# A change to a kernel

A Trainium2 kernel in Tile for eight cores. Each change is traced through the code before it is run; then its result is given, and at the end why.

## The inputs

From the reference program:

~~~python
D_MODEL = 2048
BATCH = 1
SEQ = 256
DEPTH = 1
GLA_HEADS = 4
GLA_DK = D_MODEL // (2 * GLA_HEADS)
GLA_DV = D_MODEL // GLA_HEADS
GLA_RANK = 16
GLA_TAU = 16.0
GLA_CHUNK = 64
FOX_HEADS = 8
FOX_DH = 128
FOX_BLOCK = 128
D_FF = 5632
CONV_W = 3
PLE_DIM = 256
LN_EPS = 1e-5
RMS_EPS = 1e-6
ALPHA = (2 * DEPTH) ** 0.25
BETA = (8 * DEPTH) ** -0.25
GLA_QK = GLA_HEADS * GLA_DK
GLA_V = GLA_HEADS * GLA_DV
FOX_W = FOX_HEADS * FOX_DH
SPLITS = (GLA_QK, GLA_QK, GLA_V, GLA_V, GLA_RANK,
          FOX_W, FOX_W, FOX_W, FOX_HEADS,
          D_MODEL, D_MODEL)
N_IN = sum(SPLITS)
kernel_name = "hybrid_gla_fox_gated_merge_deepnorm"
_drawn_inputs = setup_float32
def setup_float32(seed: int = 0) -> dict:
    key = jax.random.key(0)
    ks = jax.random.split(key, 24)
    f32 = jnp.float32
    def nrm(k, shape, scale):
        return jax.random.normal(k, shape, f32) * scale
    L = DEPTH
    return {
        "x": nrm(ks[0], (BATCH, SEQ, D_MODEL), 1.0),
        "p": nrm(ks[1], (DEPTH, BATCH, SEQ, PLE_DIM), 1.0),
        "w_in": nrm(ks[2], (L, D_MODEL, N_IN), D_MODEL ** -0.5),
        "w_gla_lr": nrm(ks[3], (L, GLA_RANK, GLA_QK), GLA_RANK ** -0.5),
        "b_gla_lr": nrm(ks[4], (L, GLA_QK), 0.1),
        "gla_norm_g": 1.0 + nrm(ks[5], (L, GLA_DV), 0.02),
        "b_forget": jax.random.uniform(ks[6], (L, FOX_HEADS), f32, 1.0, 5.0),
        "w_branch_gla": nrm(ks[7], (L, GLA_V, D_MODEL), GLA_V ** -0.5),
        "w_branch_fox": nrm(ks[8], (L, FOX_W, D_MODEL), FOX_W ** -0.5),
        "w_out": nrm(ks[9], (L, D_MODEL, D_MODEL), BETA * D_MODEL ** -0.5),
        "ln1_g": 1.0 + nrm(ks[10], (L, D_MODEL), 0.02),
        "ln1_b": nrm(ks[11], (L, D_MODEL), 0.02),
        "w_gate": nrm(ks[12], (L, D_MODEL, D_FF), D_MODEL ** -0.5),
        "w_up": nrm(ks[13], (L, D_MODEL, D_FF), D_MODEL ** -0.5),
        "conv_w": nrm(ks[14], (L, CONV_W, D_FF), CONV_W ** -0.5),
        "conv_b": nrm(ks[15], (L, D_FF), 0.02),
        "w_down": nrm(ks[16], (L, D_FF, D_MODEL), BETA * D_FF ** -0.5),
        "ln2_g": 1.0 + nrm(ks[17], (L, D_MODEL), 0.02),
        "ln2_b": nrm(ks[18], (L, D_MODEL), 0.02),
        "w_ple_gate": nrm(ks[19], (L, D_MODEL, D_MODEL), D_MODEL ** -0.5),
        "w_ple_proj": nrm(ks[20], (L, PLE_DIM, D_MODEL), BETA * PLE_DIM ** -0.5),
    }
def setup_float32(seed=0):
    import zlib
    import numpy as np
    out = dict(_drawn_inputs(seed))
    spreads = {}
    factors = {'w_gla_lr': 3.426,
     'b_gla_lr': 8.0,
     'gla_norm_g': 8.0,
     'ln1_g': 2.847,
     'ln1_b': 2.868,
     'conv_b': 8.0,
     'ln2_g': 2.95,
     'ln2_b': 2.962}
    for name, (base, spread) in spreads.items():
        noise = np.random.default_rng([zlib.crc32(name.encode()), seed]).standard_normal(out[name].shape)
        drawn = base * np.exp(spread * noise) if base else spread * noise
        out[name] = __import__('jax').numpy.asarray(drawn.astype(out[name].dtype))
    for name, factor in factors.items():
        out[name] = (out[name] * factor).astype(out[name].dtype)
    return out
def setup_inputs():
    return {k: jnp.asarray(v).astype(jnp.bfloat16) for k, v in setup_float32(0).items()}
~~~

## The kernel

This version passes the check below. Parts that the changes do not touch are left out, as marked.

~~~python
import ml_dtypes
import numpy as np
from concourse import mybir, bass
from concourse.replica_groups import get_hbm_peer
BF = mybir.dt.bfloat16
F32 = mybir.dt.float32
ACTF = mybir.ActivationFunctionType
OP = mybir.AluOpType
ALPHA = 2.0 ** 0.25
LN_EPS = 1e-5
WIN = 720 * 1024
WIN2 = 400 * 1024
WIN3 = 600 * 1024
ALL8 = ("core_a", "core_b", "hbm")
def input_shard_spec():
    last8 = (None, None, ALL8)
    vec8 = (None, ALL8)
    return {
        "w_gla_lr": (None, None, ("core_a", "core_b")),
        "b_gla_lr": (None, ("core_a", "core_b")),
        "gla_norm_g": (None, "hbm"),
        "w_branch_gla": last8,
        "w_branch_fox": last8,
        "w_out": last8,
        "ln1_g": vec8,
        "ln1_b": vec8,
        "w_gate": last8,
        "w_up": last8,
        "conv_w": last8,
        "conv_b": vec8,
        "w_down": last8,
        "w_ple_gate": last8,
        "w_ple_proj": last8,
    }
def kernel(tc, ins, outs):
    nc = tc.nc
    PE, V, S, G, SP = nc.tensor, nc.vector, nc.scalar, nc.gpsimd, nc.sync
    groups = [list(range(8))]
    eye = np.eye(128, dtype=np.float32)
    tri = np.triu(np.ones((128, 128), np.float32))
    low = np.where(tri.T > 0, 0.0, -1e30).astype(np.float32)
    cst_np = np.concatenate([eye, tri, low], axis=1)
    pair_np = np.zeros((8, 8, 128), np.float32)
    for k in range(8):
        for r in range(8):
            pair_np[k, r, :] = float(k // 2 == r // 2)
    oh_d = nc.inline_tensor(np.tile(np.eye(8, dtype=np.float32), (8, 1)), "oh_np")
    cst_d = nc.inline_tensor(cst_np.astype(ml_dtypes.bfloat16), "cst_np")
    pair_d = nc.inline_tensor(pair_np.reshape(8, 1024), "pair_np")
    fs_d = nc.inline_tensor(np.tile(np.array([[128.0 ** -0.5, 1.0]], np.float32), (128, 1)), "fs_np")
    w_in = ins["w_in"][0]
    with tc.sbuf_pool(name="sb", bufs=1) as sb, tc.sbuf_pool(name="ar", bufs=1) as ar, \
            tc.psum_pool(name="ps", bufs=1) as pp, tc.manual_schedule():
        def T(name, shape, dt=BF, bufs=None):
            return sb.tile(shape, dt, name=name, tag=name, bufs=bufs)
        regions = {}
        for nm, b in (("VF", 12288), ("Q", 8192), ("K", 8192), ("F", 8192), ("GR", 8192), ("MA", 8192), ("MB", 8192),
                      ("XR", 8192), ("XT", 8192), ("G1", 28672), ("G2", 16384)):
            regions[nm] = [sum(v[1] for v in regions.values()), b, 0]
        def A(where, name, shape, dt=BF, new=False):
            base, size, used = regions[where]
            if new:
                used = 0
            n = int(np.prod(shape[1:])) * (2 if dt == BF else 4)
            n = (n + 31) // 32 * 32
            assert used + n <= size, (where, name, used, n, size)
            regions[where][2] = used + n
            return ar.tile(shape, dt, name=name, offset=base + used, tag=f"ar_{name}")
        ring4 = ["acc0", "acc1", "acc2", "acc3"]
        ring6 = ["acc3", "acc0", "acc1", "acc2", "tp", "tp"]
        ring = [ring4, 0]
        def acc():
            tag = ring[0][ring[1] % len(ring[0])]
            ring[1] += 1
            return pp.tile([128, 512], F32, name="acc", tag=tag, bufs=2 if tag == "tp" else 1)
        def sm():
            return pp.tile([128, 512], F32, name="sm", tag="sm", bufs=2)
        def tpb():
            return pp.tile([128, 1024], BF, name="tpb", tag="tp", bufs=2)
        CH = (64, 192, 320, 0, 448, 576)
        def xs(X):
            return slice(X * 128, (X + 1) * 128)
        H = range(2)
        SS8 = [T(f"SS8{X}", [8, 256]) for X in H]
        OF = [T(f"OF{X}", [128, 8, 128]) for X in H]
        OG = [T(f"OG{X}", [128, 8, 2, 128]) for X in H]
        MG = [T(f"MG{X}", [128, 8, 2, 128]) for X in H]
        XG = [T(f"XG{X}", [128, 8, 2, 128]) for X in H]
        X2G = XG
        LNS = [[T(f"LNS{n}{X}", [8, 256], F32) for X in H] for n in H]
        HG = [[T(f"HG{X}_{j}", [128, 8, 128])[:] for j in range(2 - 2 * X, 6)] for X in H]
        HG[0] = [MG[0][:, 4 * i:4 * i + 4].rearrange("p r c t -> p (r c) t") for i in H] + HG[0]
        RAW = A("K", "RAW", [128, 2, 2, 2, 128], new=True)
        FX = A("K", "FX", [128, 3, 256])
        GL8 = A("K", "GL8", [128, 256])
        FL8 = A("K", "FL8", [64, 256], F32)
        shared = [RAW[:], FX[:], GL8[:], FL8[:]] + [t[:] for l in (SS8, OF, OG, MG, XG) for t in l]
        shared += [t[:] for l in LNS for t in l] + HG[0][2:] + HG[1]
        with tc.collective(replica_groups=groups, shared_outs=shared, sems=46) as cc:
            sems = list(cc.sems)
            def send(dst, src, pat):
                s = sems.pop()
                inc = cc.remote_dma_broadcast_einops(dst, src, remote_sem=s, repeat=pat)
                cc.wait_inc(s, inc, acquire=[dst])
            def pair_send(src, dst):
                s = sems.pop()
                for arm in tc.SwitchCoreId([mybir.EngineType.Pool], n=128):
                    to = get_hbm_peer(arm.pa)
                    cc.remote_dma(dst, src(arm.logical % 2), remote_sem=s, pid=to.peer_pid,
                                  routing_id=to.peer_routing_id, dma_engine_mask=to.peer_dma_mask)
                cc.wait_inc(s, 16, acquire=[dst])
            wz = T("wz", [128, 512])
            V.memset(wz[:], 0.0)
            sync = mybir.DependencyInfo(mybir.DependencyClass.Sync, mybir.DependencyReason.DATA)
            loads = []
            def load(dst, src, after=None, window=None):
                d = SP.dma_start(out=dst, in_=src)
                if after is not None:
                    tc.add_manual_dep(d.ins, after.ins.name, sync, reason="meter")
                elif window:
                    n = 0
                    for e, b in reversed(loads):
                        n += b
                        if n >= window:
                            break
                    prev = [q for q, (o, _) in enumerate(loads) if o is e][0] - 1
                    if prev >= 0:
                        tc.add_manual_dep(d.ins, loads[prev][0].ins.name, sync, reason="meter")
                loads.append((d, int(np.prod(dst.shape)) * 2))
                return d
            def kview(src):
                return src.rearrange("(j p) c -> p j c", p=128)
            def load_k(dst, src, parts=2, **kw):
                n = dst.shape[1] // parts
                for i in range(parts):
                    load(dst[:, i * n:(i + 1) * n], src[:, i * n:(i + 1) * n], **kw)
            cst = T("cst", [128, 384])
            xr = A("XR", "xr", [128, 2, 2048])
            x_in = ins["x"][0]
            def load_x(h):
                for X in H:
                    load(xr[:, X, h * 1024:(h + 1) * 1024], x_in[xs(X), h * 1024:(h + 1) * 1024])
            SP.dma_start(out=cst[:], in_=cst_d[:, :])
            load_x(0)
            apid = S.partition_id()
            vpid = V.partition_id()
            wqa = kview(w_in[:, bass.ds((apid & 1) * 1024 + (apid >> 1) * 256, 256)])
            WQ = A("Q", "WQ", [128, 16, 256])
            for i in H:
                S.dma_start(out=WQ[:, 4 * i:4 * i + 4], in_=wqa[:, 4 * i:4 * i + 4])
            S.preload_act_table_set("natural_log_exp_and_others")
            pid = SP.partition_id()
            pair = pid >> 1
            prow = T("prow", [4, 256])
            WLR = T("WLR", [128, 256])
            BCb = T("BCb", [128, 3])
            fsc = T("fsc", [128, 1], F32)
            oh = T("oh", [64, 1], F32)
            crow = A("G1", "crow", [4, 704])
            sel = T("sel", [8, 128], F32)
            pr = T("pr", [128, 2, 256])
            grow = T("grow", [32, 128])
            g2r = T("g2r", [128, 256])
            b2r = T("b2r", [128, 256])
            WPP = T("WPP", [128, 2, 256])
            def small_loads_0():
                S.dma_start(out=oh[:], in_=oh_d[:, bass.ds(apid, 1)])
                S.dma_start(out=WLR[:], in_=ins["w_gla_lr"][0].unsqueeze(0).to_broadcast([8, 16, 256]))
                S.dma_start(out=BCb[:, 0:2], in_=ins["b_gla_lr"].rearrange("o (d p) -> p (o d)", p=128))
                S.dma_start(out=BCb[:, 2:3], in_=ins["b_forget"][0:1, bass.ds(apid, 1)].partition_broadcast(128))
            def small_loads():
                load(fsc[:], fs_d[:, bass.ds(pid & 1, 1)])
                load(prow[3:4, :], ins["ln2_g"][:, bass.ds(pid * 256, 256)])
                load(sel[:], pair_d[:, bass.ds(pid * 128, 128)])
            def small_loads_1():
                G.dma_start(out=prow[0:1, :], in_=ins["gla_norm_g"][:, :])
                G.dma_start(out=prow[1:2, :], in_=ins["ln1_g"][:, :])
                G.dma_start(out=prow[2:3, :], in_=ins["ln1_b"][:, :])
            def small_loads_3():
                G.dma_start(out=crow[0:3, :], in_=ins["conv_w"][0])
                G.dma_start(out=crow[3:4, :], in_=ins["conv_b"][:, :])
                G.dma_start(out=grow[0:16, :], in_=ins["ln2_g"][0].rearrange("(j p) -> j p", p=128))
                G.dma_start(out=grow[16:32, :], in_=ins["ln2_b"][0].rearrange("(j p) -> j p", p=128))
            def small_loads_2(after):
                load(pr[:], ins["p"][0, 0].rearrange("(t p) c -> p t c", p=128), after=after)
                load(WPP[:], ins["w_ple_proj"][0].rearrange("(j p) c -> p j c", p=128))
            WGF = T("WGF", [128, 2, 40])
            V.memset(WGF[:, :, 16:32], 0.0)
            WV = A("VF", "WV", [128, 16, 256])
            WFV = A("VF", "WFV", [128, 16, 128])
            WF = A("F", "WF", [128, 16, 256])
            WGR = A("GR", "WGR", [128, 16, 256])
            WMA = A("MA", "WMA", [128, 16, 256])
            WMB = A("MB", "WMB", [128, 16, 256])
            wq = kview(w_in[:, bass.ds((pid & 1) * 1024 + pair * 256, 256)])
            lo8, hi8 = slice(0, 8), slice(8, 16)
            load_x(1)
            load(WQ[:, hi8], wq[:, hi8])
            load(WGF[:, :, 0:16], kview(w_in[bass.ds(pid * 256, 256), 6144:6160]))
            load(WGF[:, :, 32:40], kview(w_in[bass.ds(pid * 256, 256), 9232:9240]))
            load_k(WV, kview(w_in[:, bass.ds(pid * 256 + 2048, 256)]))
            idb = cst[:, 0:128]
            U = cst[:, 128:256]
            LOW = cst[:, 256:384]
            ones = T("ones", [128, 128])
            V.memset(ones[:], 1.0)
            onesf = T("onesf", [128, 128], F32)
            V.memset(onesf[:], 1.0)
            epsr = T("epsr", [128, 1], F32)
            V.memset(epsr[:], 1e-6)
            half = T("half", [128, 1], F32)
            V.memset(half[:], -0.5)
            idf = T("idf", [128, 128], F32)
            ninv = T("ninv", [8, 2], F32)
            V.memset(ninv[:, 0:1], -1.0 / 2048)
            V.memset(ninv[:, 1:2], 1.0 / 2048)
            invf = T("invf", [8, 128], F32)
            V.memset(invf[:], 1.0 / 2048)
            KE = [A("G1", f"KE{t}", [128, 2, 8, 128]) for t in H]
            for t in H:
                V.memset(KE[t][:, :, 0:4, 64:128], 0.0)
            AT = [T(f"AT{t}", [128, 128]) for t in range(3)]
            for t in H:
                V.memset(AT[t][:], 0.0)
            selb = T("selb", [8, 128])
            Ui = T("Ui", [128, 128], mybir.dt.int32)
            BC = T("BC", [128, 3], F32)
            GBc = T("GBc", [128, 32])
            PC = T("PC", [128, 2, 4], F32)
            CC = T("CC", [128, 6, 4], F32)
            pT = T("pT", [128, 2, 256])
            xT = A("XT", "xT", [128, 16, 256])
            AX = T("AX", [128, 2, 256], F32)
            def x_transpose(X, h):
                t = tpb()
                for j in range(8):
                    c = (h * 8 + j) * 128
                    PE.transpose(t[:, j * 128:(j + 1) * 128], xr[:, X, c:c + 128], idb)
                o, i = xT[:, h * 8:h * 8 + 8, xs(X)], t[:].rearrange("p (j t) -> p j t", j=8)
                if X and not h:
                    V.tensor_copy(o[:, 0:4], i[:, 0:4])
                    S.copy(o[:, 4:8], i[:, 4:8])
                else:
                    V.tensor_copy(o, i)
            def params_1():
                t = tpb()
                for h in H:
                    PE.transpose(t[:, h * 4:h * 4 + 4], prow[:, xs(h)], cst[0:4, 0:4])
                V.tensor_copy(PC[:], t[:, 0:8].rearrange("p (h c) -> p h c", h=2))
            def params_2():
                t = tpb()
                for j, c in enumerate(CH):
                    n = 64 if j == 3 else 128
                    PE.transpose(t[128 - n:128, j * 4:j * 4 + 4], crow[:, c:c + n], cst[0:4, 0:4])
                PE.transpose(t[:, 32:64], grow[:], cst[0:32, 0:32])
                cc6 = t[:, 0:24].rearrange("p (h c) -> p h c", h=6)
                V.tensor_copy(CC[:, 0:3, :], cc6[:, 0:3])
                V.tensor_copy(CC[:, 4:6, :], cc6[:, 4:6])
                V.tensor_copy(CC[64:128, 3, :], cc6[64:128, 3])
                V.tensor_copy(GBc[:], t[:, 32:64])
            def p_transpose():
                t = tpb()
                for h in H:
                    for X in H:
                        PE.transpose(t[:, (h * 2 + X) * 128:(h * 2 + X + 1) * 128], pr[:, X, xs(h)], idb)
                V.tensor_copy(pT[:], t[:, 0:512].rearrange("p (h t) -> p h t", h=2))
            VV = A("G2", "VV", [128, 2, 256])
            FV = A("G2", "FV", [128, 2, 128])
            NL = [T(f"NL{i}", [128, 2]) for i in H]
            XS = A("K", "XS", [128, 2, 256])
            GP = A("K", "GP", [16, 256])
            FP = A("K", "FP", [40, 256], F32)
            def x_slice():
                return V.tensor_copy(XS[:], xT[:, bass.ds(vpid * 2, 2), :])
# ... lines 275 to 283 left out
            def values(X, w, n, out, hook=None):
                p = acc()
                for k in range(16):
                    if k == 10 and hook:
                        hook()
                    PE.matmul(p[:, 0:n], lhsT=xT[:, k, xs(X)], rhs=w[:, k, :], start=(k == 0), stop=(k == 15))
                S.copy(out[:, X, :], p[:, 0:n])
            B = A("G1", "B", [128, 2, 256], F32)
            la = A("XR", "la", [128, 2, 256], F32, new=True)
            tb = A("XR", "tb", [128, 2, 256], F32)
            EQ = [A("XR", f"EQ{X}", [128, 2, 128], F32) for X in H]
            EX = [A("XR", f"EX{X}", [128, 2, 128], F32) for X in H]
            BX = T("BX", [128, 2, 2], F32)
            KD = [[A("G1", f"KD{d}{h}", [128, 4, 64 * (h + 1)], F32) for h in H] for d in H]
            def decay_u():
                p = sm()
                for d in H:
                    PE.matmul(p[:, d * 256:d * 256 + 256], lhsT=WLR[:, xs(d)], rhs=GL8[:], start=True, stop=True)
                p = p[:].rearrange("p (d t) -> p d t", d=2)
                for d in H:
# ... lines 304 to 308 left out
            def decay_b():
                V.scalar_tensor_tensor(la[:], tb[:], -1.0, la[:], OP.mult, OP.min)
                for d in H:
                    V.tensor_tensor_scan(B[:, d, :], onesf[:, 0:1].to_broadcast([128, 256]), la[:, d, :], 0.0,
                                         OP.mult, OP.add)
                V.tensor_scalar(BX[:, :, 0:1], B[:, :, 127:128], 1.0 / 16, None, OP.mult)
                V.tensor_scalar(BX[:, :, 1:2], B[:, :, 127:128], -1.0 / 16, None, OP.mult)
# ... lines 316 to 326 left out
            def decay_eq(X):
                S.activation(EQ[X][:], EQ[X][:], ACTF.Exp, scale=1.0 / 16)
            def decay_ke(X):
                for d in H:
                    for h in (1, 0):
                        S.activation(KE[X][:, d, h * 4:h * 4 + 4, 0:64 * (h + 1)], KD[d][h][:], ACTF.Exp, scale=1.0 / 16)
            def decay_x(X):
                for d in H:
                    S.activation(EX[X][:, d, :], B[:, d, xs(X)], ACTF.Exp, bias=BX[:, d, X:X + 1],
                                 scale=(2 * X - 1) / 16.0)
            nl = T("nl", [128, 2], F32)
            nt = T("nt", [128, 2], F32)
            def forget_mm():
                p = sm()
                for X in H:
                    PE.matmul(p[:, X:X + 1], lhsT=FL8[:, xs(X)], rhs=oh[:], start=True, stop=True)
                V.tensor_scalar(nl[:], p[:, 0:2], BC[:, 2:3], None, OP.add)
            def forget():
                V.scalar_tensor_tensor(nt[:], nl[:], -1.0, nl[:], OP.mult, OP.min)
                V.tensor_scalar(nl[:], nl[:], -1.0, 0.0, OP.mult, OP.max)
                S.activation(nt[:], nt[:], ACTF.Exp)
                S.activation(nt[:], nt[:], ACTF.Ln, bias=1.0)
            def forget_b():
                V.tensor_tensor(nl[:], nl[:], nt[:], OP.add)
                V.tensor_copy(NL[0][:], nl[:])
                V.tensor_tensor(NL[1][:], nl[:], NL[0][:], OP.subtract)
            def proj(X, ws, name="acc"):
                p = acc()
                for i, (w, c) in enumerate(ws):
                    for k in range(16):
                        PE.matmul(p[:, xs(i)], lhsT=w[:, k, xs(c)], rhs=xT[:, k, xs(X)], start=(k == 0), stop=(k == 15))
                return p
            QT = [A("G1", f"QT{X}", [128, 2, 128]) for X in H]
            QX = A("G1", "QX", [128, 2, 128])
            KX = A("G1", "KX", [128, 2, 128])
            FQ = A("G2", "FQ", [128, 2, 128])
            FK = A("G2", "FK", [128, 2, 128])
            praw = [None, None]
            q_slot, k_slot = vpid & 1, (vpid + 1) & 1
            def raw_mm(ks, ds=H):
                for d in ds:
                    if ks[0] == 0:
                        praw[d] = acc()
                    for k in ks:
                        PE.matmul(praw[d][:, 0:256], lhsT=WQ[:, k, xs(d)], rhs=xT[:, k, :], start=(k == 0), stop=(k == 15))
            def raw_out(d):
                return RAW[:, 0, :, d, :], praw[d][:, 0:256].rearrange("p (x t) -> p x t", x=2)
            def raw_send():
                pair_send(lambda odd: RAW[:, 0], RAW[:, 1])
            def q_post(X):
                for d in H:
                    q = RAW[:, bass.ds(q_slot, 1), X, d, :]
                    o = slice(d, d + 1)
                    V.scalar_tensor_tensor(QT[X][:, o, :], q, 1.0 / 16, EQ[X][:, o, :], OP.mult, OP.mult)
            def k_post(X):
                for d in H:
                    k = RAW[:, bass.ds(k_slot, 1), X, d, :]
                    for h in H:
                        w = 64 * (h + 1)
                        o = KE[X][:, d, h * 4:h * 4 + 4, 0:w]
                        V.tensor_tensor(o, o, k[:, :, 0:w].to_broadcast([128, 4, w]), OP.mult)
            def qk_x():
                for d in H:
                    o = slice(d, d + 1)
                    V.scalar_tensor_tensor(QX[:, o, :], RAW[:, bass.ds(q_slot, 1), 1, d, :], 1.0 / 16, EX[1][:, o, :],
                                           OP.mult, OP.mult)
                    V.tensor_tensor(KX[:, o, :], RAW[:, bass.ds(k_slot, 1), 0, d, :], EX[0][:, o, :], OP.mult)
# ... lines 394 to 401 left out
            def fqk_send():
                pair_send(lambda odd: FX[:, 1 - odd], FX[:, 2])
            def fqk_get():
                V.tensor_copy(FQ[:].rearrange("p (o x) t -> p o (x t)", o=1), FX[:, bass.ds((vpid & 1) * 2, 1)])
                V.tensor_copy(FK[:].rearrange("p (o x) t -> p o (x t)", o=1), FX[:, bass.ds(((vpid + 1) & 1) + 1, 1)])
            def sigmoid(out, src, tmp):
                V.tensor_scalar(tmp, src, -40.0, None, OP.max)
                S.activation(tmp, tmp, ACTF.Exp, scale=-1.0)
                S.activation(tmp, tmp, ACTF.Ln, bias=1.0)
                S.activation(out, tmp, ACTF.Exp, scale=-1.0)
            GS = [A("G2", f"GS{X}", [128, 2, 128], F32) for X in H]
            GO = [A("G2", f"GO{X}", [128, 2, 128], F32) for X in H]
            pgr = [None, None]
            def gate_mm(X, c):
                if c == 0:
                    pgr[X] = acc()
                for k in range(16):
                    PE.matmul(pgr[X][:, xs(c)], lhsT=WGR[:, k, xs(c)], rhs=xT[:, k, xs(X)], start=(k == 0), stop=(k == 15))
            def gate(X):
                p = pgr[X]
                sigmoid(GS[X][:], p[:, 0:256].rearrange("p (c t) -> p c t", c=2), GS[X][:])
            def gate_g(X):
                for c in H:
                    V.scalar_tensor_tensor(GS[X][:, c, :], pgr[X][:, xs(c)], PC[:, c, 0:1], GS[X][:, c, :],
                                           OP.mult, OP.mult)
            def gate_post(X):
                V.tensor_tensor(GO[X][:], GO[X][:], GS[X][:], OP.mult)
            SG = [T(f"SG{X}", [128, 4, 128], F32) for X in H]
            pm_ = [None]
            def merge_gates(X, i, hooks=None, cs=H):
                w = (WMA, WMB)[i]
                if 0 in cs:
                    pm_[0] = acc()
                p = pm_[0]
                for c in cs:
                    for k in range(16):
                        if hooks and (c, k) in hooks:
                            hooks[c, k]()
                        PE.matmul(p[:, xs(c)], lhsT=w[:, k, xs(c)], rhs=xT[:, k, xs(X)], start=(k == 0), stop=(k == 15))
                if 1 not in cs:
                    return
                sg = SG[X][:, 2 * i:2 * i + 2, :]
                sigmoid(sg, p[:, 0:256].rearrange("p (c t) -> p c t", c=2), sg)
            P = A("G2", "P", [128, 2, 256])
            PT = A("G2", "PT", [128, 3, 128])
            mx = T("mx", [128, 2], F32)
            su = T("su", [128, 2], F32)
            FO = T("FO", [128, 2, 128])
            def fox_scores(X):
                w = 128 * (X + 1)
                ps = pp.tile([128, 512], F32, name="ps", tag="tp", bufs=2)
                PE.matmul(ps[:, 0:w], lhsT=FQ[:, X, :], rhs=FK[:].rearrange("p x t -> p (x t)")[:, 0:w], start=True, stop=False)
                for n in NL:
                    b = [n[:, i:i + 1].to_broadcast([128, 128]) for i in H]
                    PE.matmul(ps[:, 0:128], lhsT=b[0], rhs=U, start=False, stop=False)
                    if X == 1:
                        PE.matmul(ps[:, 128:256], lhsT=b[0], rhs=ones[:], start=False, stop=False)
                        PE.matmul(ps[:, 128:256], lhsT=b[1], rhs=U, start=False, stop=False)
                PE.matmul(ps[:, X * 128:w], lhsT=idb, rhs=LOW, start=False, stop=True)
                V.tensor_reduce(mx[:, X:X + 1], ps[:, 0:w], mybir.AxisListType.X, OP.max, negate=True)
                S.activation(P[:, X, 0:w], ps[:, 0:w], ACTF.Exp, bias=mx[:, X:X + 1], accum_out=su[:, X:X + 1])
            def fox_p(X):
                w = 128 * (X + 1)
                V.reciprocal(su[:, X:X + 1], su[:, X:X + 1])
                V.tensor_scalar(P[:, X, 0:w], P[:, X, 0:w], su[:, X:X + 1], None, OP.mult)
            def fox_pt(X):
                t = tpb()
                for s in range(X + 1):
                    PE.transpose(t[:, xs(s)], P[:, X, xs(s)], idb)
                V.tensor_copy(PT[:, X:2 * X + 1, :], t[:, 0:128 * (X + 1)].rearrange("p (i t) -> p i t", i=X + 1))
            fo_ins = []
            def fox_out(X):
                po = sm()
                for s in range(X + 1):
                    PE.matmul(po[:, 0:128], lhsT=FV[:, s, :], rhs=PT[:, X + s, :], start=(s == 0), stop=(s == X))
                fo_ins.append(V.tensor_copy(FO[:, X, :], po[:, 0:128]))
                send(OF[X][:], FO[:, X, :], "R p t -> S p R t")
# ... lines 479 to 489 left out
            def gla_x():
                px = sm()
                for d in H:
                    PE.matmul(px[:, 0:128], lhsT=KX[:, d, :], rhs=QX[:, d, :], start=(d == 0), stop=(d == 1))
                S.copy(AT[2][:], px[:, 0:128])
            def gla_o(X):
                pg = pp.tile([128, 512], F32, name="pg", tag="tp", bufs=2)
                for c in H:
                    if X == 1:
                        PE.matmul(pg[:, xs(c)], lhsT=VV[:, 0, xs(c)], rhs=AT[2][:], start=True, stop=False)
                    PE.matmul(pg[:, xs(c)], lhsT=VV[:, X, xs(c)], rhs=AT[X][:], start=(X == 0), stop=True)
                o = pg[:, 0:256].rearrange("p (c t) -> p c t", c=2)
                S.activation(sq[X][:], o, ACTF.Square)
                V.tensor_copy(GO[X][:], o)
            def gla_ss(X, mid=None):
                pss = sm()
                for c in H:
                    PE.matmul(pss[0:1, 0:128], lhsT=ones[:, 0:1], rhs=sq[X][:, c, :], start=(c == 0), stop=(c == 1))
                if mid:
                    mid()
# ... lines 510 to 512 left out
            def gla_norm_a(X):
                p8 = sm()
                for i in H:
                    PE.matmul(p8[:, 0:128], lhsT=selb[:], rhs=SS8[X][:, xs(i)], start=(i == 0), stop=(i == 1))
                S.activation(rs[X][:], p8[:, 0:128], ACTF.Ln, scale=1.0 / 512, bias=epsr[:, 0:1])
                S.activation(rs[X][:], rs[X][:], ACTF.Exp, scale=-0.5)
            def gla_norm_b(X):
                V.tensor_tensor(OGs[:, X], GO[X][:], rs[X][:].unsqueeze(1).to_broadcast([128, 2, 128]), OP.mult)
                send(OG[X][:], OGs[:, X], "R p c t -> S p R c t")
            def warm(n):
                p = sm()
                for _ in range(n):
                    PE.matmul(p[:], lhsT=wz[:, 0:128], rhs=wz[:], start=True, stop=True)
            first, second = range(8), range(8, 16)
            warm(6)
# ... lines 528 to 541 left out
            wgr = kview(w_in[:, bass.ds(pid * 256 + 4096, 256)])
            load(WGR[:, lo8], wgr[:, lo8], after=gp_ins)
            raw_mm(range(11, 16), (0,))
            V.tensor_copy(*raw_out(0))
# ... lines 546 to 548 left out
            V.tensor_copy(BC[:], BCb[:])
            load(WGR[:, hi8], wgr[:, hi8], after=raw_ins)
            load_k(WF, kview(w_in[:, bass.ds((pid & 1) * 1024 + pair * 256 + 6160, 256)]))
            small_loads()
# ... lines 553 to 555 left out
            WBF = T("WBF", [128, 8, 256])
# ... lines 557 to 595 left out
            fqk(1, range(10, 16))
            fqk_send()
            gla_x()
            values(0, WFV, 128, FV)
            ring[1] += 1
            gla_o(1)
            gate(1)
            values(1, WFV, 128, FV)
            gla_ss(1, fqk_get)
            def fox_0():
                fox_scores(0)
                fox_p(0)
                gla_norm_a(0)
            def fox_01():
                fox_pt(0)
                gate_post(0)
                gla_norm_b(0)
                fox_p(1)
            def fox_1():
                fox_pt(1)
                gate_g(1)
                gate_post(1)
                gla_norm_b(1)
            merge_gates(0, 0, {(0, 13): fox_0}, (0,))
            fox_scores(1)
            merge_gates(0, 0, {(1, 3): fox_01, (1, 6): lambda: gla_norm_a(1), (1, 10): lambda: fox_out(0)}, (1,))
            merge_gates(0, 1, {(0, 7): fox_1, (0, 14): lambda: fox_out(1)})
            params_2()
            V.tensor_scalar(AX[:], xT[:, bass.ds(vpid * 2, 2), :], ALPHA, None, OP.mult)
            WBG = A("XR", "WBG", [128, 16, 256], new=True)
            load_k(WBG, kview(ins["w_branch_gla"][0]), 4, window=WIN2)
            WO = A("Q", "WO", [128, 16, 256], new=True)
            load_k(WO[:, 0:4], kview(ins["w_out"][0])[:, 0:4], 1, window=WIN2)
            load_k(WO[:, 4:16], kview(ins["w_out"][0])[:, 4:16], 3, after=fo_ins[0])
            WGA = []
            def load_gu(i, g, ks, after=None, window=WIN2):
                c, n, m = ((0, 448, 2), (448, 256, 4))[i]
                src = kview(ins[("w_gate", "w_up")[g]][0][:, c:c + n])
                for k in range(ks.start, ks.stop, m):
                    load(WGA[i][:, k:k + m, g * n:(g + 1) * n], src[:, k:k + m], after=after if k == ks.start else None,
                         window=window)
            WGA.append(A("G1", "WG0", [128, 16, 896], new=True))
            load_gu(0, 0, slice(0, 2), after=fo_ins[0])
            WGA.append(A("G2", "WG1", [128, 16, 512], new=True))
            WPL = A("K", "WPL", [128, 16, 256], new=True)
            MS = T("MS", [128, 2, 2, 128])
            t1 = T("t1", [128, 2, 128], F32)
            t2 = T("t2", [128, 2, 128], F32)
            pbf = [None, None]
            def branch(X, c):
                pg = acc()
                for k in range(16):
                    PE.matmul(pg[:, 0:128], lhsT=WBG[:, k, xs(c)], rhs=OG[X][:, k // 2, k % 2, :],
                              start=(k == 0), stop=(k == 15))
                V.tensor_tensor(t1[:, c, :], pg[:, 0:128], SG[X][:, c, :], OP.mult)
                if c == 0:
                    pbf[X] = acc()
                pf = pbf[X][:, xs(c)]
                for r in range(8):
                    PE.matmul(pf, lhsT=WBF[:, r, xs(c)], rhs=OF[X][:, r, :], start=(r == 0), stop=(r == 7))
                V.tensor_tensor(t2[:, c, :], pf, SG[X][:, 2 + c, :], OP.mult)
                last = V.tensor_tensor(MS[:, X, c, :], t1[:, c, :], t2[:, c, :], OP.add)
                send(MG[X][:, :, c, :], MS[:, X, c, :], "R p t -> S p R t")
                return last
            Z = [A("F", f"Z{X}", [128, 2, 128], F32, new=(X == 0)) for X in H]
            ZZ = [A("F", f"ZZ{X}", [128, 2, 2, 128]) for X in H]
            X1 = [A("XT", f"X1{X}", [128, 2, 128], new=(X == 0)) for X in H]
            AXX = [A("F", f"AXX{X}", [128, 2, 128], F32) for X in H]
            AG = [A("XR", f"AG{X}", [128, 2, 128], F32, new=(X == 0)) for X in H]
            BP = A("XR", "BP", [128, 2, 256], F32)
            NM = [T(f"NM{X}", [1, 128]) for X in H]
            nmu = [T(f"nmu{X}", [128, 1]) for X in H]
            PPj = A("F", "PPj", [128, 2, 256], F32)
            srow = A("GR", "srow", [1, 256], new=True)
            BBb = A("GR", "BBb", [128, 256], F32)
            rows = [[A("GR", f"row{n}{X}", [1, 256], F32) for X in H] for n in H]
            pst = [None, None]
            def ln_z(X, c, resid):
                V.tensor_tensor(Z[X][:, c, :], resid, po[X][c][:, 0:128], OP.add)
                S.activation(ZZ[X][:, c, 1, :], Z[X][:, c, :], ACTF.Square)
                V.tensor_copy(ZZ[X][:, c, 0, :], Z[X][:, c, :])
            def ln_stats(n, X, c):
                if c == 0:
                    pst[X] = sm()
                PE.matmul(pst[X][0:1, 0:256], lhsT=ones[:, 0:1], rhs=ZZ[X][:, c].rearrange("p a t -> p (a t)"),
                          start=(c == 0), stop=(c == 1))
                if c == 1:
                    S.copy(rows[n][X][:], pst[X][0:1, 0:256])
                    send(LNS[n][X][:], rows[n][X][:], "R p f -> S (R p) f")
            st2 = [T(f"st2{X}", [128, 8], F32) for X in H]
            def rstd_cols(n, X):
                q = st2[X]
                p = sm()
                PE.matmul(p[:, 0:2], lhsT=LNS[n][X][:, 0:128], rhs=ninv[:], start=True, stop=True)
                PE.matmul(p[:, 2:3], lhsT=LNS[n][X][:, 128:256], rhs=invf[:, 0:1], start=True, stop=True)
                V.tensor_copy(q[:, 0:3], p[:, 0:3])
                V.tensor_scalar(q[:, 3:4], q[:, 1:2], q[:, 0:1], q[:, 2:3], OP.mult, OP.add)
                V.tensor_scalar(q[:, 3:4], q[:, 3:4], 0.0, LN_EPS, OP.max, OP.add)
                G.tensor_tensor(q[:, 4:5], q[:, 3:4], half[:], OP.pow)
            def ln_apply_a(X):
                st = pst[X] = sm()
                PE.matmul(st[:, 0:128], lhsT=invf[:], rhs=LNS[0][X][:, 0:128], start=True, stop=True)
                V.tensor_tensor(Z[X][:], Z[X][:], st[:, 0:128].unsqueeze(1).to_broadcast([128, 2, 128]), OP.subtract)
            def ln_apply_b(X, out, dst):
                st, z = pst[X], Z[X]
                PE.matmul(st[:, 128:256], lhsT=st2[X][:, 4:5].to_broadcast([128, 128]), rhs=idf[:], start=True, stop=True)
                for c in H:
                    V.scalar_tensor_tensor(z[:, c, :], z[:, c, :], PC[:, c, 1:2], st[:, 128:256], OP.mult, OP.mult)
                    last = S.activation(out[:, c, :], z[:, c, :], ACTF.Identity, bias=PC[:, c, 2:3])
                    send(dst[:, :, c, :], out[:, c, :], "R p t -> S p R t")
                return last
            po = [None, None]
            even_odd = [*range(0, 16, 2), *range(1, 16, 2)]
            def out_mm(X, c, ks=even_odd):
                if c == 0 and ks[0] == 0:
                    po[X] = [acc(), acc()]
                for k in ks:
                    PE.matmul(po[X][c][:, 0:128], lhsT=WO[:, k, xs(c)], rhs=MG[X][:, k // 2, k % 2, :],
                              start=(k == 0), stop=(k == 15))
            def ple_proj():
                for X in H:
                    p = acc()
                    for j in H:
                        PE.matmul(p[:, 0:256], lhsT=pT[:, j, xs(X)], rhs=WPP[:, j, :], start=(j == 0), stop=(j == 1))
                    S.activation(PPj[:, X, :], p[:, 0:256], ACTF.Copy, scale=0.5)
            sc = T("sc", [128, 2, 2])
            def sums_of_gate():
                p = sm()
                gb = GBc[:].rearrange("p (g k) -> p g k", g=2)
                for c in H:
                    for k in range(16):
                        PE.matmul(p[:, c * 2:c * 2 + 2], lhsT=WPL[:, k, xs(c)], rhs=gb[:, :, k],
                                  start=(k == 0), stop=(k == 15))
                S.copy(sc[:], p[:, 0:4].rearrange("p (c g) -> p c g", c=2))
            def sums_rows():
                p = sm()
                for c in H:
                    PE.matmul(p[0:1, xs(c)], lhsT=sc[:, c, 0:1], rhs=idb, start=True, stop=True)
                S.copy(srow[:], p[0:1, 0:256])
                p = pp.tile([128, 512], F32, name="pbb", tag="tp", bufs=2)
                for c in H:
                    PE.matmul(p[:, xs(c)], lhsT=sc[:, c, 1:2].to_broadcast([128, 128]), rhs=idb, start=True, stop=True)
                S.copy(BBb[:], p[:, 0:256])
            GB = A("MA", "GB", [128, 6, 258], F32, new=True)
            Y = [A("MA", f"y{i}", [128, 128], F32) for i in H]
# ... lines 741 to 748 left out
            def gate_copy(X, p, j, ps, src):
                S.copy(GB[ps, j, 2 + X * 128:130 + X * 128], p[src, 0:128])
            def ggate_mm(X, i):
                p = up_tile(X, i * 128)
                gate_copy(X, p, *((3, hi, lo), (0, hi, lo), (1, hi, lo), (2, hi, lo))[i])
                if i < 3:
                    gate_copy(X, p, i, lo, hi)
                return p
            def up_mm(X, j):
                return up_tile(X, 512 + j * 128 if j < 3 else 1152 + (j - 4) * 128)
            def gate_mm_b(X, j):
                gate_copy(X, up_tile(X, 896 + (j - 4) * 128), j, full, full)
            def up_end(X, u1):
                pm = ggate_mm(X, 3)
                conv(X, 1, u1)
                posts = [conv(X, 3, pm, True)]
                u = up_mm(X, 2)
                gate_mm_b(X, 4)
                posts.append(conv(X, 2, u, True))
                for post in posts:
                    post()
# ... lines 770 to 781 left out
                def post():
                    h = T("h", [128, 128], BF, bufs=4)
                    V.tensor_tensor(h[ps, :], y[ps, :], up[ps, 0:128], OP.mult)
                    send(HG[X][j][ps], h[ps, :], "R p t -> S p R t")
# ... lines 786 to 789 left out
            WD = [A(n, f"WD{j}", [128, 4 if j == 3 else 8, 256], new=new)
                  for j, (n, new) in enumerate((("VF", 1), ("VF", 0), ("VF", 0), ("GR", 0), ("MB", 1), ("MB", 0)))]
            def load_down(j, **kw):
                for i in H:
                    if j == 3:
                        load(WD[3][(hi, lo)[i]], wd[0:64, i::2], **kw)
                    else:
                        load(WD[j][:, i * 4:i * 4 + 4], wd[CH[j]:CH[j] + 128, i * 4:i * 4 + 4], **kw)
            def pack(X):
                t = HG[X][3].rearrange("p (r o) t -> p r o t", o=2)
                S.copy(t[lo, :, 0], t[hi, :, 1])
            even, odd = range(0, 16, 2), range(1, 16, 2)
            branch(0, 0)
            ms_ins = branch(0, 1)
            small_loads_2(ms_ins)
            load_gu(0, 0, slice(2, 16), window=WIN3)
            load_gu(0, 1, slice(0, 8), window=WIN3)
            merge_gates(1, 0)
            V.memset(GB[:, :, 0:2], 0.0)
            merge_gates(1, 1, cs=(0,))
            for c in H:
                out_mm(0, c, even)
            for c in H:
                out_mm(0, c, odd)
                ln_z(0, c, AX[:, c, 0:128])
            merge_gates(1, 1, {(1, 12): lambda: (ln_stats(0, 0, 0), ln_stats(0, 0, 1))}, (1,))
            S.preload_act_table_set("gelu_apprx_tanh_and_others")
            branch(1, 0)
            rstd_cols(0, 0)
            ln_apply_a(0)
            branch(1, 1)
            x1_ins = ln_apply_b(0, X1[0], XG[0])
            load_gu(0, 1, slice(8, 16), after=x1_ins, window=WIN)
            for g in H:
                load_gu(1, g, slice(0, 16), window=WIN)
            ring[:] = [ring6, 0]
            p_transpose()
            for c in H:
                out_mm(1, c, even)
            ple_proj()
            V.tensor_scalar(AXX[0][:], X1[0][:], ALPHA, None, OP.mult)
            for c in H:
                V.tensor_scalar(AG[0][:, c, :], AXX[0][:, c, :], PC[:, c, 3:4], None, OP.mult)
            for c in H:
                out_mm(1, c, odd)
                ln_z(1, c, AX[:, c, 128:256])
            ggate_mm(0, 0)
            ln_stats(0, 1, 0)
            ln_stats(0, 1, 1)
            ggate_mm(0, 1)
            ggate_mm(0, 2)
            conv(0, 0, up_mm(0, 0))
            for j in range(6):
                load_down(j, window=WIN2)
            load_k(WPL, kview(ins["w_ple_gate"][0]), 4, window=WIN2)
            load(g2r[:], ins["ln2_g"][0:1, bass.ds(pid * 256, 256)].partition_broadcast(128))
            load(b2r[:], ins["ln2_b"][0:1, bass.ds(pid * 256, 256)].partition_broadcast(128))
            rstd_cols(0, 1)
            ln_apply_a(1)
            pu = up_mm(0, 1)
            ln_apply_b(1, X1[1], XG[1])
            up_end(0, pu)
            ggate_mm(1, 0)
            ggate_mm(1, 1)
            pu = up_mm(1, 0)
            ggate_mm(1, 2)
            conv(1, 0, pu)
            pu = up_mm(1, 1)
            pack(0)
            up_end(1, pu)
            ZB = [A("G1", f"ZB{X}", [128, 2, 2, 128], new=(X == 0)) for X in H]
            X2s = [A("G1", f"X2s{X}", [128, 2, 128]) for X in H]
            XO = [A("G1", f"XO{X}", [128, 256], F32) for X in H]
            VG = [A("G1", f"VG{X}", [128, 256], F32) for X in H]
            TH = [A("G1", f"TH{X}", [128, 256]) for X in H]
            OV = [T(f"ov{X}", [128, 2, 128]) for X in H]
            def ln2_send(X, c):
                def z():
                    V.tensor_tensor(ZB[X][:, c, 0, :], AXX[X][:, c, :], po[X][c][:, 0:128], OP.add)
                    S.activation(ZB[X][:, c, 1, :], ZB[X][:, c, 0, :], ACTF.Square)
                if X and c:
                    z()
                V.scalar_tensor_tensor(X2s[X][:, c, :], po[X][c][:, 0:128], PC[:, c, 3:4], AG[X][:, c, :], OP.mult, OP.add)
                send(X2G[X][:, :, c, :], X2s[X][:, c, :], "R p t -> S p R t")
                if not (X and c):
                    z()
            def ln2_stats(X, c):
                if c == 0:
                    pst[X] = sm()
                PE.matmul(pst[X][0:1, 0:256], lhsT=ones[:, 0:1], rhs=ZB[X][:, c].rearrange("p a t -> p (a t)"),
                          start=(c == 0), stop=(c == 1))
                if c == 1:
                    S.copy(rows[1][X][:], pst[X][0:1, 0:256])
                    send(LNS[1][X][:], rows[1][X][:], "R p f -> S (R p) f")
            def ln2_apply(X):
                rstd_cols(1, X)
                V.tensor_copy(nmu[X][:], st2[X][:, 0:1])
            def ln2_rows(X):
                t = sm()
                PE.matmul(t[0:1, 0:128], lhsT=nmu[X][:], rhs=idb, start=True, stop=True)
                S.copy(NM[X][:], t[0:1, 0:128])
            px = [None, None]
            def ple_x(X):
                px[X] = pp.tile([128, 512], F32, name="px", tag="tp", bufs=2)
                for c in H:
                    PE.matmul(px[X][:, xs(c)], lhsT=X2s[X][:, c, :], rhs=idb, start=(c == 0), stop=False)
            def ple_y(X):
                t = px[X]
                PE.matmul(t[:, 0:256], lhsT=NM[X][:], rhs=g2r[0:1, :], start=False, stop=True)
                V.scalar_tensor_tensor(XO[X][:], t[:, 0:256], st2[X][:, 4:5], BP[:, X, :], OP.mult, OP.add)
            def ple_mm(p, X, c0, n, ks):
                for k in ks:
                    PE.matmul(p[:, 0:n], lhsT=X2G[X][:, k // 2, k % 2, :], rhs=WPL[:, k, c0:c0 + n],
                              start=(k == 0), stop=False)
            def ple_end(p, X, c0, n):
                cs = slice(c0, c0 + n)
                PE.matmul(p[:, 0:n], lhsT=NM[X][:], rhs=srow[:, cs], start=False, stop=True)
                V.scalar_tensor_tensor(VG[X][:, cs], p[:, 0:n], st2[X][:, 4:5], BBb[:, cs], OP.mult, OP.add)
                S.activation(TH[X][:, cs], VG[X][:, cs], ACTF.Tanh, scale=0.5)
            def ple_mul(X, c0, n):
                cs = slice(c0, c0 + n)
                V.tensor_tensor(VG[X][:, cs], TH[X][:, cs], PPj[:, X, cs], OP.mult)
            def ple_post(X, c0, n):
                cs = slice(c0, c0 + n)
                return V.tensor_tensor(OV[X][:].rearrange("p c t -> p (c t)")[:, cs], VG[X][:, cs], XO[X][:, cs], OP.add)
            def ple_send(X, c):
                send(OG[X][:, :, c, :], OV[X][:, c, :], "R p t -> S p R t")
            def store(X, ps=full):
                return SP.dma_start(out=outs[0][0, X * 128 + ps.start:X * 128 + ps.stop, :],
                                    in_=OG[X][ps].rearrange("p r c t -> p (r c t)"))
# ... lines 920 to 988 left out
            tc.add_manual_dep(d.ins, last.ins.name, sync, reason="order")
# ... lines 990 to 992 left out
~~~

## The check

Each version is built for the chip and then run in the instruction-level simulator with its race detector on. The run must end, and the outputs must be finite and agree with the reference within bounds. A version can fail by a data race, a semaphore race, a deadlock, NaN or inf, wrong values, a read of memory that it has not written, or a refusal by the build. The simulator fills memory that was never written with NaN and refuses most reads of bytes that still belong to an earlier tile. Tile gives a tile its slot at its first write; tiles of one tag take their slots in the order in which the code first writes them, while other ready work may be reordered; a deadlock over slots is found when the kernel is built.

## Change 1, to the kernel above

~~~diff
--- before.py
+++ after.py
@@ -45,6 +45,10 @@
         for r in range(8):
             pair_np[k, r, :] = float(k // 2 == r // 2)
     oh_d = nc.inline_tensor(np.tile(np.eye(8, dtype=np.float32), (8, 1)), "oh_np")
+    avg_np = np.zeros((8, 2, 131), np.float32)
+    avg_np[:, 0, 0:128] = avg_np[:, 0, 129] = avg_np[:, 1, 130] = 1.0 / 2048
+    avg_np[:, 0, 128] = -1.0 / 2048
+    avg_d = nc.inline_tensor(avg_np.reshape(16, 131), "avg_np")
     cst_d = nc.inline_tensor(cst_np.astype(ml_dtypes.bfloat16), "cst_np")
     pair_d = nc.inline_tensor(pair_np.reshape(8, 1024), "pair_np")
     fs_d = nc.inline_tensor(np.tile(np.array([[128.0 ** -0.5, 1.0]], np.float32), (128, 1)), "fs_np")
@@ -87,7 +91,7 @@
         MG = [T(f"MG{X}", [128, 8, 2, 128]) for X in H]
         XG = [T(f"XG{X}", [128, 8, 2, 128]) for X in H]
         X2G = XG
-        LNS = [[T(f"LNS{n}{X}", [8, 256], F32) for X in H] for n in H]
+        LNS = [[T(f"LNS{n}{X}", [16, 128], F32) for X in H] for n in H]
         HG = [[T(f"HG{X}_{j}", [128, 8, 128])[:] for j in range(2 - 2 * X, 6)] for X in H]
         HG[0] = [MG[0][:, 4 * i:4 * i + 4].rearrange("p r c t -> p (r c) t") for i in H] + HG[0]
         RAW = A("K", "RAW", [128, 2, 2, 2, 128], new=True)
@@ -156,7 +160,7 @@
             BCb = T("BCb", [128, 3])
             fsc = T("fsc", [128, 1], F32)
             oh = T("oh", [64, 1], F32)
-            crow = A("G1", "crow", [4, 704])
+            crow = T("crow", [4, 704])
             sel = T("sel", [8, 128], F32)
             pr = T("pr", [128, 2, 256])
             grow = T("grow", [32, 128])
@@ -171,6 +175,7 @@
             def small_loads():
                 load(fsc[:], fs_d[:, bass.ds(pid & 1, 1)])
                 load(prow[3:4, :], ins["ln2_g"][:, bass.ds(pid * 256, 256)])
+                load(avg[:], avg_d[:, :])
                 load(sel[:], pair_d[:, bass.ds(pid * 128, 128)])
             def small_loads_1():
                 G.dma_start(out=prow[0:1, :], in_=ins["gla_norm_g"][:, :])
@@ -211,11 +216,11 @@
             half = T("half", [128, 1], F32)
             V.memset(half[:], -0.5)
             idf = T("idf", [128, 128], F32)
-            ninv = T("ninv", [8, 2], F32)
-            V.memset(ninv[:, 0:1], -1.0 / 2048)
-            V.memset(ninv[:, 1:2], 1.0 / 2048)
-            invf = T("invf", [8, 128], F32)
-            V.memset(invf[:], 1.0 / 2048)
+            one2 = T("one2", [128, 2, 2])
+            V.memset(one2[:], 0.0)
+            for i in H:
+                V.memset(one2[:, i, i:i + 1], 1.0)
+            avg = T("avg", [16, 131], F32)
             KE = [A("G1", f"KE{t}", [128, 2, 8, 128]) for t in H]
             for t in H:
                 V.memset(KE[t][:, :, 0:4, 64:128], 0.0)
@@ -620,7 +625,6 @@
             fox_scores(1)
             merge_gates(0, 0, {(1, 3): fox_01, (1, 6): lambda: gla_norm_a(1), (1, 10): lambda: fox_out(0)}, (1,))
             merge_gates(0, 1, {(0, 7): fox_1, (0, 14): lambda: fox_out(1)})
-            params_2()
             V.tensor_scalar(AX[:], xT[:, bass.ds(vpid * 2, 2), :], ALPHA, None, OP.mult)
             WBG = A("XR", "WBG", [128, 16, 256], new=True)
             load_k(WBG, kview(ins["w_branch_gla"][0]), 4, window=WIN2)
@@ -668,7 +672,7 @@
             PPj = A("F", "PPj", [128, 2, 256], F32)
             srow = A("GR", "srow", [1, 256], new=True)
             BBb = A("GR", "BBb", [128, 256], F32)
-            rows = [[A("GR", f"row{n}{X}", [1, 256], F32) for X in H] for n in H]
+            rows = [[A("GR", f"row{n}{X}", [2, 128], F32) for X in H] for n in H]
             pst = [None, None]
             def ln_z(X, c, resid):
                 V.tensor_tensor(Z[X][:, c, :], resid, po[X][c][:, 0:128], OP.add)
@@ -677,24 +681,24 @@
             def ln_stats(n, X, c):
                 if c == 0:
                     pst[X] = sm()
-                PE.matmul(pst[X][0:1, 0:256], lhsT=ones[:, 0:1], rhs=ZZ[X][:, c].rearrange("p a t -> p (a t)"),
-                          start=(c == 0), stop=(c == 1))
+                for i in H:
+                    PE.matmul(pst[X][0:2, 0:128], lhsT=one2[:, i, :], rhs=ZZ[X][:, c, i, :], start=(c == i == 0),
+                              stop=(c == i == 1))
                 if c == 1:
-                    S.copy(rows[n][X][:], pst[X][0:1, 0:256])
+                    S.copy(rows[n][X][:], pst[X][0:2, 0:128])
                     send(LNS[n][X][:], rows[n][X][:], "R p f -> S (R p) f")
             st2 = [T(f"st2{X}", [128, 8], F32) for X in H]
             def rstd_cols(n, X):
                 q = st2[X]
                 p = sm()
-                PE.matmul(p[:, 0:2], lhsT=LNS[n][X][:, 0:128], rhs=ninv[:], start=True, stop=True)
-                PE.matmul(p[:, 2:3], lhsT=LNS[n][X][:, 128:256], rhs=invf[:, 0:1], start=True, stop=True)
+                PE.matmul(p[:, 0:3], lhsT=LNS[n][X][:], rhs=avg[:, 128:131], start=True, stop=True)
                 V.tensor_copy(q[:, 0:3], p[:, 0:3])
                 V.tensor_scalar(q[:, 3:4], q[:, 1:2], q[:, 0:1], q[:, 2:3], OP.mult, OP.add)
                 V.tensor_scalar(q[:, 3:4], q[:, 3:4], 0.0, LN_EPS, OP.max, OP.add)
                 G.tensor_tensor(q[:, 4:5], q[:, 3:4], half[:], OP.pow)
             def ln_apply_a(X):
                 st = pst[X] = sm()
-                PE.matmul(st[:, 0:128], lhsT=invf[:], rhs=LNS[0][X][:, 0:128], start=True, stop=True)
+                PE.matmul(st[:, 0:128], lhsT=avg[:, 0:128], rhs=LNS[0][X][:], start=True, stop=True)
                 V.tensor_tensor(Z[X][:], Z[X][:], st[:, 0:128].unsqueeze(1).to_broadcast([128, 2, 128]), OP.subtract)
             def ln_apply_b(X, out, dst):
                 st, z = pst[X], Z[X]
@@ -827,6 +831,7 @@
             for c in H:
                 out_mm(1, c, even)
             ple_proj()
+            params_2()
             V.tensor_scalar(AXX[0][:], X1[0][:], ALPHA, None, OP.mult)
             for c in H:
                 V.tensor_scalar(AG[0][:, c, :], AXX[0][:, c, :], PC[:, c, 3:4], None, OP.mult)
@@ -876,10 +881,11 @@
             def ln2_stats(X, c):
                 if c == 0:
                     pst[X] = sm()
-                PE.matmul(pst[X][0:1, 0:256], lhsT=ones[:, 0:1], rhs=ZB[X][:, c].rearrange("p a t -> p (a t)"),
-                          start=(c == 0), stop=(c == 1))
+                for i in H:
+                    PE.matmul(pst[X][0:2, 0:128], lhsT=one2[:, i, :], rhs=ZB[X][:, c, i, :], start=(c == i == 0),
+                              stop=(c == i == 1))
                 if c == 1:
-                    S.copy(rows[1][X][:], pst[X][0:1, 0:256])
+                    S.copy(rows[1][X][:], pst[X][0:2, 0:128])
                     send(LNS[1][X][:], rows[1][X][:], "R p f -> S (R p) f")
             def ln2_apply(X):
                 rstd_cols(1, X)
~~~

### Trace

1. Inventory, in diff order.
- New inline tensor `avg_d`, [16,131] fp32.
- `LNS` becomes four [16,128] fp32 tiles, previously [8,256].
- `crow` moves from arena G1 to its own `sb` tile.
- `small_loads` gains one SP load of `avg`.
- `ninv` and `invf` go; `one2` [128,2,2] bf16 and `avg` [16,131] fp32 come.
- `params_2()` moves from after the second `merge_gates(0, 1, ...)` to after `ple_proj()`; it uses a `tp` bank.
- `rows` becomes [2,128].
- `ln_stats` and `ln2_stats` each issue two M=2 matmuls into an `sm` bank.
- `rstd_cols` uses one matmul for three columns; `ln_apply_a` takes `avg[:, 0:128]`.

2. Row order of the constant. `avg_np` is (8,2,131), so `reshape(16, 131)` puts (r,i) on row 2r+i. The send pattern "R p f -> S (R p) f" with p=2 puts core R's row p on row 2R+p: core 0 fills rows 0 and 1, core 3 rows 6 and 7, core 7 rows 14 and 15. Row 2R must therefore be the sum and 2R+1 the sum of squares; step 3 tests that.

3. Statistics matmuls. `one2` is zeroed, then `one2[:, i, i:i+1]` is set to 1, so `one2[:,0,:]` is [1,0] and `one2[:,1,:]` is [0,1].
- c=0,i=0: `c == i == 0` is true, so start is set. Row 0 gets the sum of `ZZ[X][:,0,0,:]` (z), row 1 gets 0.
- c=0,i=1: start and stop are false. Row 0 adds 0, row 1 adds the squares.
- c=1,i=0: neither flag; row 0 adds z of c=1.
- c=1,i=1: `c == i == 1` sets stop; row 1 adds the squares.

`ln_z` writes plane 1 with `ACTF.Square` and plane 0 with a copy of Z, which matches step 2. `ZB` has the same planes: 0 is the sum and 1 its square.

4. Do the accumulate bits survive between c=0 and c=1? The Trainium skill's PSUM page says a start clears the 2 KiB bank in the quadrants written, and later writes add where the bit is set. The first matmul sets the bits of columns 0 to 127; the other three hit the same columns with both rows named, so they add. The tile owns its bank: in the X=0 chain other work goes to `acc` tags, and in the X=1 chain `ln_stats(0, 1, 0)` and `ln_stats(0, 1, 1)` are adjacent. No foreign start falls in this bank, so the sums stay.

5. Reading the sums. `rstd_cols` contracts K=16: column 128 is -1/2048 on even rows, 129 is +1/2048 on even rows, 130 is 1/2048 on odd rows. Hence q0=-mean, q1=mean, q2=E[z²], and `q1*q0+q2` is the variance. The former order was the `ninv` pair (-,+) and then the squares: identical. `ln_apply_a` uses columns 0 to 127, 1/2048 on even rows and 0 on odd rows, so every output partition gets the mean. `ln2_apply` takes `st2[X][:, 0:1]`, still -mean.

6. Operand legality. `LNS` and `avg` are both fp32, both start at partition 0 with 16 partitions; outputs are [128,3] and [128,128] fp32 in one bank. `avg[:, 128:131]` starts at byte 512, aligned to 4. In `ln_stats` both operands are bf16 on 128 partitions and the output is [2,128] from partition 0. `S.copy(rows, pst[0:2,0:128])` matches in shape. All legal.

7. The send with p=2. Is a source of two partitions covered by the semaphore count? `send` passes whatever `inc` the call returns to `cc.wait_inc(s, inc, acquire=[dst])`, so no constant tied to p=1 remains. Destination rows 2R and 2R+1 are disjoint between cores, and all 16 are filled before the read. One semaphore is popped per send as before; the 46 is unaffected.

8. Who writes `avg` first? `load(avg[:], avg_d[:, :])` is inside `small_loads`, and the Python name `avg` is assigned with the other constants, before the later call `small_loads()` following `BC`. The closure resolves. All 16×131 elements are loaded, and Tile orders that write before the first matmul in `rstd_cols(0, 0)`. The extra `loads` entry counts 16·131·2 = 4192 bytes and can only shift a metering edge to another earlier SP load. An edge backward along the SP queue makes no cycle.

9. `crow` lifetime. In G1, `crow` would have been buried by `WG0` (`new=True`, 16·896·2 = 28672 bytes, all of G1), whose loads precede the new `params_2()`. With `T("crow", [4, 704])` the bytes are its own. `small_loads_3` fills rows 0 to 2 and row 3; `grow` was already a `T` tile and receives all 32 rows. The call site of `small_loads_3` is left out, but the old, earlier read already needed it to be before. The other G1 tiles shift down by 1408 bytes, up to the next `new=True`, still 32-byte multiples.

10. Readers of `CC` and `GBc`. Conv's body is partly left out, but its first call, `conv(0, 0, up_mm(0, 0))`, comes after the moved `params_2()`. `GBc` is read by `sums_of_gate`, which also needs `WPL`, whose loads are issued later still. No earlier printed call reads either; the written half of `CC[:, 3]` is unchanged.

11. `tp` slots at the new place. `ring[:] = [ring6, 0]` gives `po[1]` acc3 and acc0, and `ple_proj` acc1 and acc2. On tag `tp` the order is `p_transpose`, `params_2`, then the tiles of `ggate_mm(0, 0)` and `ggate_mm(0, 1)`, assuming one `acc()` per `up_tile`, whose body is partly left out. The `p_transpose` slot is freed by the copy to `pT`, which stands ahead on the Vector queue and is needed by `ple_proj` anyway. The `params_2` slot is freed by its four Vector copies, which need only its own transposes. Neither holds anything waiting on a later `ggate_mm`; no slot cycle arises.

12. Space. `sb` gains 1408 for `crow`, about 544 for `avg` and 32 for `one2`; it loses 4·512 in `LNS`, 512 in `invf` and 32 in `ninv`: a net fall of about 600 bytes. In GR, `rows` shrink from 1024 to 512 bytes each; `WD3` then spans 3584 to 5632, within 8192.

13. Weighing. No fault is found. Layout, constants and accumulation flags agree; the riskiest new access is `params_2` reading `crow` after G1 has been handed to `WG0`, closed by `crow = T("crow", [4, 704])`. A removed `invf` or `ninv` in an unseen line would be the residual risk; every printed use is replaced. The forecast is a pass.

Verdict before the run: it passes the check (chance of passing: 90 in 100).

### Result

The version passed the check.

## Why change 1 passed

A near version deadlocked:

~~~text
concourse.bass_interp.DeadlockException: Deadlock detected!
Tile WG0_1117 (needed by I-1118, InstDMACopy from kernel.py::121) is waiting for a slot of tag 'ar_WG0' of pool 'ar' (bufs=1); live tiles on the bytes of that tag's free slots: crow_158.
If tiles on the same bytes must be live at the same time, give one of them other bytes, for example with offset= or a larger ring window.
Core 0, ins I-1219, InstDMACopy from kernel.py::121 deadlocked waiting for instruction I-1118, InstDMACopy from kernel.py::121 to start in instruction I-1219
[cut]
~~~

From that version to this one:

~~~diff
--- before.py
+++ after.py
@@ -161,5 +161,5 @@
             fsc = T("fsc", [128, 1], F32)
             oh = T("oh", [64, 1], F32)
-            crow = A("G1", "crow", [4, 704])
+            crow = T("crow", [4, 704])
             sel = T("sel", [8, 128], F32)
             pr = T("pr", [128, 2, 256])
~~~

The change moves `params_2()`, the reader of `crow`, from before the branch stage to after `ple_proj()`. That is the easy place to break. In the arena, `crow` sat in region G1, and `WGA.append(A("G1", "WG0", [128, 16, 896], new=True))` takes all 28672 bytes of G1: 16·896·2 = 28672.

The loads into `WG0` are issued ahead of `params_2()` in its new place: `load_gu(0, 0, slice(0, 2), after=fo_ins[0])`, then the `WIN3` loads and `load_gu(0, 1, slice(8, 16), after=x1_ins, window=WIN)`.

The near version kept `crow = A("G1", "crow", [4, 704])`. Its message says `WG0_1117`, needed by the DMA I-1118, waits for a slot of `ar_WG0` while `crow_158` is live on those bytes. Core 0's I-1219, a later DMA from the same `load` line, then waits for I-1118 to start. `crow` is freed only after the transposes in `params_2()`. In the printed code `params_2()` stands behind `p_transpose()` and `ple_proj()`, which read `pr` and `WPP`, and `small_loads_2(ms_ins)` issues those two loads on the SP queue after the first `WG0` load. That closes the cycle by the code's order; the cut message does not print that part.

`crow = T("crow", [4, 704])` gives the tile bytes in `sb`, so `WG0` no longer waits for it. The rule comes from the message: a tile's first write waits until live tiles on its bytes are released.

On a chip. No chip run of this version is shown, and a pass in the simulator leaves that open.

The trace in hindsight. The forecast was right. Step 9 decided it: it put `crow` under `WG0`, checked 28672 bytes, and closed the risk with the `T` line. The near run confirms that overlap as a deadlock at build.

Step 9's "The other G1 tiles shift down by 1408 bytes" is right for those placed before `WG0`, whose `new=True` starts the region again: 704·2 = 1408, a multiple of 32.

Step 12's "`WD3` then spans 3584 to 5632" holds: `srow` 512, `BBb` 1024 and four rows of 512 end at 3584, and 4·256·2 = 2048 more gives 5632.

Step 12's net fall also recounts: 1408 + 544 + 32 against 2048 + 512 + 32 is 608.

Steps 9 to 11 leaned in part on left-out lines: the call of `small_loads_3`, conv's body and `up_tile`. The pass settles those doubts for the simulator only.

Step 1 is wrong in one detail: it speaks of a second `merge_gates(0, 1, ...)`, but the code has only one such call. Step 9's "buried" also misnames the failure: `WG0` does not overwrite the live `crow` but waits for it, so the fault is a deadlock.

To carry over. When the only reader of an arena tile is moved later, check every tile that reuses its bytes and is first written before the new place, and whether the moved reader stands behind work that needs that write or a load issued behind it on the same queue.
